# A change to a kernel

A Trainium2 kernel in Tile for eight cores. Each change is traced through the code before it is run; then its result is given, and at the end why.

## The inputs

From the reference program:

~~~python
D_MODEL = 1024
BATCH = 1
SEQ = 512
DEPTH = 1
SSD_EXPAND = 2
D_INNER = SSD_EXPAND * D_MODEL
SSD_HEAD_DIM = 64
SSD_HEADS = D_INNER // SSD_HEAD_DIM
SSD_GROUPS = 8
D_STATE = 128
SSD_CONV = 4
SSD_CHUNK = 128
SSD_CONV_DIM = D_INNER + 2 * SSD_GROUPS * D_STATE
SSD_NORM_GROUP = D_INNER // SSD_GROUPS
ATTN_WINDOWS = (128, 512, 2048)
ATTN_DILATIONS = (1, 4, 16)
ATTN_N_GROUPS = 3
ATTN_HEADS_PER_GROUP = 8
ATTN_HEAD_DIM = 64
ATTN_BLOCK = 128
ATTN_WIDTH = ATTN_N_GROUPS * ATTN_HEADS_PER_GROUP * ATTN_HEAD_DIM
ATTN_OUT = ATTN_HEADS_PER_GROUP * ATTN_HEAD_DIM
D_FF = 2816
FFN_CONV = 3
EPS = 1e-6
IN_WIDTHS = (D_INNER, SSD_CONV_DIM, SSD_HEADS, ATTN_WIDTH, ATTN_WIDTH, ATTN_WIDTH, D_MODEL, D_MODEL)
IN_SPLITS = tuple(sum(IN_WIDTHS[:i + 1]) for i in range(len(IN_WIDTHS) - 1))
D_IN_PROJ = sum(IN_WIDTHS)
kernel_name = 'hybrid_ssd_dilated_attn_block'
~~~

The reference program's inputs, by name, type and shape, before any split over the cores:

~~~text
x: bfloat16 [1, 512, 1024]
norm1_g: bfloat16 [1, 1024]
w_in: bfloat16 [1, 1024, 12832]
ssd_conv_w: bfloat16 [1, 4, 4096]
ssd_conv_b: bfloat16 [1, 4096]
dt_bias: bfloat16 [1, 32]
a_log: bfloat16 [1, 32]
d_skip: bfloat16 [1, 32]
ssd_norm_g: bfloat16 [1, 2048]
w_ssd_proj: bfloat16 [1, 2048, 1024]
q_norm_g: bfloat16 [1, 64]
k_norm_g: bfloat16 [1, 64]
w_attn_proj: bfloat16 [1, 512, 1024]
w_out: bfloat16 [1, 1024, 1024]
norm2_g: bfloat16 [1, 1024]
w_up: bfloat16 [1, 1024, 5632]
ffn_conv_w: bfloat16 [1, 3, 5632]
ffn_conv_b: bfloat16 [1, 5632]
w_down: bfloat16 [1, 2816, 1024]
~~~

## The kernel

This version passes the check below. Parts that the changes do not touch are left out, as marked.

~~~python
from concourse import mybir
import concourse.bass as bass
A = mybir.AluOpType
AF = mybir.ActivationFunctionType
AX = mybir.AxisListType
BF = mybir.dt.bfloat16
F32 = mybir.dt.float32
FH = mybir.dt.float16
G = [list(range(8))]
NEG = -1e30
EPS = 1e-6
LNEXP, EXPTANH = "natural_log_exp_and_others", "exp_and_others"
Z0, XS0, B0, C0, DT0 = 0, 2048, 4096, 5120, 6144
Q0, K0, V0, GS0, GA0 = 6176, 7712, 9248, 10784, 11808
def input_shard_spec():
    return {}
def kernel(tc, ins, outs):
    nc = tc.nc
    out = outs[0]
    w_in = ins["w_in"]
    with (
        tc.sbuf_pool(name="const", bufs=1) as cp,
# ... lines 23 to 27 left out
    ):
        _n = [0]
        def bank(shape=(128, 512), dt=F32):
            _n[0] += 1
            return pp.tile(list(shape), dt, name=f"bk{_n[0]}", tag="bk")
        def dbank(shape=(128, 1024), dt=F32):
            _n[0] += 1
            return pd.tile(list(shape), dt, name=f"db{_n[0]}", tag="db")
        ident = cp.tile([128, 128], BF, name="ident")
        identh = cp.tile([128, 128], FH, name="identh")
        ones = cp.tile([128, 128], BF, name="ones")
        onesh = cp.tile([128, 128], FH, name="onesh")
        blk = cp.tile([128, 128], BF, name="blk")
        tri = cp.tile([128, 128], BF, name="tri")
        ntri = cp.tile([128, 128], BF, name="ntri")
        maskL = cp.tile([128, 128], BF, name="maskL")
        mask7 = cp.tile([128, 7, 128], BF, name="mask7")
        maskb = cp.tile([128, 256], BF, name="maskb")
        vr1 = cp.tile([10, 128], BF, name="vr1")
        vrow = cp.tile([30, 128], BF, name="vrow")
        vrow2 = cp.tile([24, 128], BF, name="vrow2")
        vc1 = cp.tile([128, 11], F32, name="vc1")
        vcol = cp.tile([128, 30], F32, name="vcol")
        fcol = cp.tile([128, 24], F32, name="fcol")
        xoT = cp.tile([128, 8, 64], F32, name="xoT")
        epst = cp.tile([128, 1], F32, name="epst")
        wssd = wb.tile([128, 16, 1024], BF, name="wssd")
        wat = wb.tile([64, 8, 1024], BF, name="wat")
        wout = wb.tile([128, 8, 1024], BF, name="wout")
        wup = wb.tile([128, 8, 2, 352], BF, name="wup")
        gsr = cp.tile([128, 8, 64], BF, name="gsr")
        gar = cp.tile([128, 8, 64], BF, name="gar")
        yar = cp.tile([64, 8, 64], BF, name="yar")
        ys0 = cp.tile([128, 8, 64], BF, name="ys0")
        ys1 = cp.tile([128, 8, 64], BF, name="ys1")
        R_QK = 8
        R_CW, R_CB, R_NG, R_G2, R_FW, R_FB = 0, 16, 20, 22, 0, 18
        xt = wp.tile([128, 4, 1024], BF, name="xt", tag="t_xt")
        hT = wp.tile([128, 8, 512], FH, name="hT", tag="t_hT")
        wqk = wp.tile([128, 8, 6, 64], BF, name="wqk", tag="t_wqk")
        wxs = wp.tile([128, 8, 256], BF, name="wxs", tag="t_wxs")
        wBC = wp.tile([128, 2, 8, 128], BF, name="wBC", tag="t_wBC")
        wv = wp.tile([128, 8, 3, 64], BF, name="wv", tag="t_wv")
        wz = wp.tile([128, 8, 256], BF, name="wz", tag="t_wz")
        wg = wp.tile([128, 2, 8, 128], BF, name="wg", tag="t_wg")
        xo = wp.tile([64, 1024], BF, name="xo", tag="t_xo")
        junk = [wp.tile([128, 1024], BF, name=f"junk{i}", tag=f"t_j{i}") for i in range(2)]
        xns = [wp.tile([128, 1024], FH, name=f"xn{i}", tag=f"t_xn{i}") for i in range(2)]
        with tc.sbuf_pool(name="pa", bufs=1) as pa, tc.sbuf_pool(name="pa2", bufs=2) as pa2:
            gp = nc.gpsimd
            def sel(t, cmp, base, chan, step, n, fill):
                gp.affine_select(out=t, in_=t, pattern=[[step, n]], compare_op=cmp, fill=fill, base=base, channel_multiplier=chan)
            for c in range(4):
# ... lines 81 to 94 left out
            hb = pa.tile([128, 3, 4], BF, name="hb")
            cw, cb = ins["ssd_conv_w"], ins["ssd_conv_b"]
            fw, fb = ins["ffn_conv_w"], ins["ffn_conv_b"]
            def rows(dst_row, n, src):
                gp.dma_start(out=vrow[dst_row:dst_row + n, :], in_=src)
            for i, nm in enumerate(("dt_bias", "a_log", "d_skip")):
# ... lines 101 to 106 left out
            rows(R_G2, 8, ins["norm2_g"][0, :].rearrange("(k p) -> k p", p=128))
            def wl(dst, base, mul, n):
                nc.sync.dma_start(out=dst, in_=w_in[0, :, bass.ds(pid * mul + base, n)].rearrange("(k p) n -> p k n", p=128))
            wdt = pa.tile([128, 8, 4], BF, name="wdt")
# ... lines 111 to 143 left out
            Qt = [pa.tile([128, 512], FH, name=f"Qt{g}") for g in range(3)]
            K01 = pa.tile([128, 512], FH, name="K01")
            K2 = pa.tile([128, 512], FH, name="K2")
            nc.vector.memset(Qt[0][64:128, :], 0.0)
            nc.vector.memset(Qt[1][0:64, :], 0.0)
            nc.vector.memset(Qt[2][64:128, :], 0.0)
            nc.vector.memset(K2[64:128, :], 0.0)
            uc = {j: pa.tile([128, 515], FH, name=f"uc{j}") for j in (2, 3)}
            for j in uc:
                nc.vector.memset(uc[j][:, 0:3], 0.0)
            gp.memset(mask7[:], 0.0)
            gp.memset(maskb[:], 0.0)
            sel(maskb[:, 0:128], A.is_ge, 0, 1, -1, 128, NEG)
            sel(maskb[:, 128:256], A.is_ge, 0, 1, -1, 128, NEG)
            for i in range(7):
                lo, hi = ((0, 31) if i < 3 else (0, 32) if i == 3 else (1, 32))
                sel(mask7[:, i, :], A.is_ge, -lo, 1, -1, 128, NEG)
                sel(mask7[:, i, :], A.is_ge, hi, -1, 1, 128, NEG)
            def col(r, lo=0, hi=128):
                return vcol[lo:hi, r:r + 1]
            def fcl(r, lo=0, hi=128):
                return fcol[lo:hi, r:r + 1]
            nc.scalar.preload_act_table_set(LNEXP)
            def warm(n, lhsT, rhs):
                wp_ = bank()
                for i in range(n):
                    nc.tensor.matmul(wp_[:].rearrange("p (a b) -> p a b", b=rhs.shape[-1]), lhsT=lhsT, rhs=rhs, start=True, stop=True)
            warm(6, ident[:], ident[:].unsqueeze(1).to_broadcast([128, 4, 128]))
            xT = [dbank((128, 4, 512), FH), dbank((128, 4, 512), FH)]
            sss = [pa.tile([128, 2], F32, name=f"ss{c}") for c in range(4)]
            for c in range(4):
# ... lines 175 to 179 left out
                for c2 in done:
                    ss = sss[c2]
                    nc.scalar.activation(ss[:, 1:2], ss[:, 0:1], AF.Ln, bias=epst[:], scale=1.0 / 1024)
                    rs = pa2.tile([128, 1], F32, name="rs")
# ... lines 184 to 194 left out
            for k in range(8):
                if k % 4 < 2:
                    nc.vector.tensor_scalar(out=hT[:, k, :], in0=xT[k // 4][:, k % 4, :], scalar1=vc1[:, k:k + 1], scalar2=None, op0=A.mult)
                else:
                    nc.scalar.activation(hT[:, k, :], xT[k // 4][:, k % 4, :], AF.Copy, scale=vc1[:, k:k + 1])
            def proj(lhs):
                p = bank()
                for k in range(8):
                    nc.tensor.matmul(p[:], lhsT=lhs(k), rhs=hT[:, k, :], start=k == 0, stop=k == 7)
                return p
            hbf = pa.tile([128, 3, 4], F32, name="hbf")
            dcol = pa.tile([128, 2], F32, name="dcol")
            ea = pa.tile([128, 4], F32, name="ea")
            dx = pa.tile([128, 4, 4], F32, name="dx")
            du = pa.tile([128, 4, 4], F32, name="du")
            dl = pa.tile([128, 4, 4], F32, name="dl")
            dts = pa.tile([128, 4, 4], F32, name="dts")
            apos = pa.tile([128, 4, 4], F32, name="apos")
            ahi = pa.tile([128, 4, 4], BF, name="ahi")
            alo = pa.tile([128, 4, 4], BF, name="alo")
            dtps = []
            def dt_mm():
                dtp = bank()
                for c in range(4):
                    for k in range(8):
                        nc.tensor.matmul(dtp[:, c * 4:c * 4 + 4], lhsT=hT[:, k, c * 128:(c + 1) * 128], rhs=wdt[:, k, :], start=k == 0, stop=k == 7)
                dtps.append(dtp)
            def dt_ew():
# ... lines 223 to 232 left out
                nc.vector.scalar_tensor_tensor(out=dts[:], in0=dx[:], scalar=0.0, in1=dl[:], op0=A.max, op1=A.add)
                nc.vector.tensor_tensor(out=apos[:], in0=dts[:], in1=ea[:].unsqueeze(1).to_broadcast([128, 4, 4]), op=A.mult)
                nc.vector.tensor_copy(ahi[:], apos[:])
                nc.vector.tensor_tensor(out=alo[:], in0=apos[:], in1=ahi[:], op=A.subtract)
            nat = lambda ap: ap.rearrange("p (l r) -> p l r", r=4)
            res = lambda ap: ap.rearrange("p (r l) -> p l r", r=4)
            def qk_a(t):
                p = proj(lambda k: wqk[:, k, 2 * t:2 * t + 2, :].rearrange("p a b -> p (a b)"))
                sq = pa2.tile([128, 512], BF, name="sq")
                nc.scalar.activation(sq[:], p[:], AF.Square)
                sp = bank()
                nc.tensor.matmul(sp[:], lhsT=blk[:], rhs=sq[:], start=True, stop=True)
                return p, sp
            def qk_b(t, p, sp):
                lnv = pa2.tile([128, 512], F32, name="lnv")
                nc.scalar.activation(lnv[:], sp[:], AF.Ln, bias=epst[:], scale=1.0 / 64)
                rsq = lnv
                nc.scalar.activation(rsq[:], lnv[:], AF.Exp, scale=-0.5)
                dsts = (((0, 64, Qt[0], 0), (64, 128, Qt[1], 64)), ((0, 128, K01, 0),), ((0, 64, Qt[2], 0), (64, 128, K2, 0)))[t]
                for lo, hi, d, o in dsts:
                    nc.vector.scalar_tensor_tensor(
                        out=res(d[o:o + hi - lo, :]), in0=nat(p[lo:hi, :]), scalar=vc1[lo:hi, R_QK + t:R_QK + t + 1],
                        in1=nat(rsq[lo:hi, :]), op0=A.mult, op1=A.mult,
                    )
            acs = pa.tile([128, 4, 4], F32, name="acs")
            def ssd_cum():
                acsp = bank()
                nc.tensor.matmul(acsp[:, 0:16], lhsT=tri[:], rhs=ahi[:].rearrange("p c h -> p (c h)"), start=True, stop=False)
                nc.tensor.matmul(acsp[:, 0:16], lhsT=tri[:], rhs=alo[:].rearrange("p c h -> p (c h)"), start=False, stop=True)
                nc.vector.tensor_copy(acs[:].rearrange("p c h -> p (c h)"), acsp[:, 0:16])
            btot = pa.tile([128, 4, 4], F32, name="btot")
            Eb = [pa.tile([128, 2, 384], BF, name=f"E{hp}") for hp in range(2)]
            Lb = pa.tile([128, 4, 512], BF, name="Lb")
            def ssd_decay(hp):
                bc = dbank((128, 2, 512))
                for h2 in range(2):
                    h = 2 * hp + h2
                    for c in range(4):
                        cs = slice(c * 128, (c + 1) * 128)
                        nc.tensor.matmul(bc[:, h2, cs], lhsT=ahi[:, c, h:h + 1].to_broadcast([128, 128]), rhs=ntri[:], start=c == 0, stop=False, skip_group_check=True)
                        nc.tensor.matmul(bc[:, h2, cs], lhsT=alo[:, c, h:h + 1].to_broadcast([128, 128]), rhs=ntri[:], start=False, stop=c == 3, skip_group_check=True)
                nc.vector.tensor_copy(btot[:, :, 2 * hp:2 * hp + 2].rearrange("p c h -> p h c"), bc[:].rearrange("p h (c l) -> p h c l", c=4)[:, :, :, 127])
                nc.scalar.activation(Eb[hp][:], bc[:, :, 128:], AF.Exp)
                return bc
            def ssd_L(hp, bc):
                for h2 in range(2):
                    h = 2 * hp + h2
                    o = bc[:, h2, :].rearrange("p (c l) -> p c l", c=4)
                    nc.tensor.matmul(o, lhsT=tri[:], rhs=ahi[:, :, h:h + 1].to_broadcast([128, 4, 128]), start=False, stop=False, skip_group_check=True)
                    nc.tensor.matmul(o, lhsT=tri[:], rhs=alo[:, :, h:h + 1].to_broadcast([128, 4, 128]), start=False, stop=False, skip_group_check=True)
                    nc.tensor.matmul(o, lhsT=ident[:], rhs=maskL[:].unsqueeze(1).to_broadcast([128, 4, 128]), start=False, stop=True, skip_group_check=True)
                nc.scalar.activation(Lb[:, 2 * hp:2 * hp + 2, :], bc[:], AF.Exp)
            xbc = [pa.tile([128, 512], BF, name=f"xbc{j}") for j in range(4)]
            xsT, BT, CT = xbc[0:2], xbc[2], xbc[3]
            def conv_a(j):
                p = proj(lambda k: wxs[:, k, 128 * j:128 * j + 128])
                acc = pa2.tile([128, 512], F32, name="acc")
                cwc = R_CW + 4 * j
                nc.scalar.activation(acc[:], p[:], AF.Identity, bias=col(R_CB + j), scale=col(cwc + 3))
                for i in range(1, 4):
                    nc.vector.scalar_tensor_tensor(out=acc[:, i:], in0=p[:, 0:512 - i], scalar=col(cwc + 3 - i), in1=acc[:, i:], op0=A.mult, op1=A.add)
                return acc
            diag = pa.tile([128, 2, 5, 128], FH, name="diag")
            def conv_diag():
                for j in (2, 3):
                    for i in range(5):
                        gp.tensor_scalar(out=diag[:, j - 2, i, :], in0=identh[:], scalar1=col(R_CB + j if i == 4 else R_CW + 4 * j + i), scalar2=None, op0=A.mult)
            def conv_u(j):
                p = proj(lambda k: wBC[:, j - 2, k, :])
                nc.scalar.copy(uc[j][:, 3:515], p[:])
                pc = bank()
                for i in range(4):
                    nc.tensor.matmul(pc[:], lhsT=diag[:, j - 2, i, :], rhs=uc[j][:, i:i + 512], start=i == 0, stop=False)
                nc.tensor.matmul(pc[:].rearrange("p (a b) -> p a b", a=4), lhsT=diag[:, j - 2, 4, :], rhs=onesh[:].unsqueeze(1).to_broadcast([128, 4, 128]), start=False, stop=True)
                return pc
            def conv_b(j, acc):
                th = pa2.tile([128, 512], F32, name="th")
                nc.scalar.activation(th[:], acc[:], AF.Tanh)
                nc.vector.scalar_tensor_tensor(out=xbc[j][:], in0=th[:], scalar=1.0, in1=acc[:], op0=A.add, op1=A.mult)
            vs = pa.tile([128, 4, 192], BF, name="vs")
            def v_proj(hh):
                p = bank()
                for r2 in range(2):
                    r = 2 * hh + r2
                    for k in range(8):
                        nc.tensor.matmul(p[:, r2 * 192:r2 * 192 + 192], lhsT=hT[:, k, :].rearrange("p (l r) -> p r l", r=4)[:, r, :],
                                         rhs=wv[:, k, :, :].rearrange("p a b -> p (a b)"), start=k == 0, stop=k == 7)
                nc.scalar.copy(vs[:, 2 * hh:2 * hh + 2, :].rearrange("p a b -> p (a b)"), p[:, 0:384])
            CBT = pa.tile([128, 512], BF, name="CBT")
            X = pa.tile([128, 16, 64], BF, name="X")
            Bs = pa.tile([128, 3, 128], BF, name="Bs")
            CTd = [pa.tile([128, 384], BF, name=f"ctd{h}") for h in range(4)]
            prev = [None]
            def ssd_X():
                xtp = bank((128, 4, 256), BF)
                for c in range(4):
                    cs = slice(c * 128, (c + 1) * 128)
                    for j in range(2):
                        nc.tensor.transpose(xtp[:, c, j * 128:(j + 1) * 128], xsT[j][:, cs], ident[:])
                nc.vector.tensor_tensor(out=X[:], in0=xtp[:].rearrange("p c (h d) -> p (c h) d", h=4), in1=dts[:].rearrange("p c h -> p (c h)").unsqueeze(2).to_broadcast([128, 16, 64]), op=A.mult)
            def ssd_B():
                btp = bank((128, 4, 128), BF)
                for c in range(3):
                    nc.tensor.transpose(btp[:, c, :], BT[:, c * 128:(c + 1) * 128], ident[:])
                nc.scalar.copy(Bs[:], btp[:, 0:3, :])
            def ssd_CB():
                cbp = bank()
                for c in range(4):
                    cs = slice(c * 128, (c + 1) * 128)
                    nc.tensor.matmul(cbp[:, cs], lhsT=BT[:, cs], rhs=CT[:, cs], start=True, stop=True)
                nc.scalar.copy(CBT[:], cbp[:])
                for h in range(4):
                    gp.tensor_tensor(out=CTd[h][:], in0=CT[:, 128:], in1=Eb[h // 2][:, h % 2, :], op=A.mult)
                for h in range(4):
                    nc.vector.tensor_tensor(out=Lb[:, h, :], in0=Lb[:, h, :], in1=CBT[:], op=A.mult)
            dec = pa.tile([128, 4, 4], F32, name="dec")
            cdec = pa.tile([128, 4, 4], F32, name="cdec")
            def ssd_dec():
                nc.vector.tensor_tensor(out=dec[:], in0=btot[:], in1=acs[:], op=A.add)
                nc.scalar.activation(dec[:], dec[:], AF.Exp)
                nc.scalar.activation(cdec[:], btot[:], AF.Exp)
            def ssd_states():
                Xd = pa.tile([128, 12, 64], BF, name="Xd")
                nc.vector.tensor_tensor(out=Xd[:], in0=X[:, 0:12, :], in1=dec[:, 0:3, :].rearrange("p c h -> p (c h)").unsqueeze(2).to_broadcast([128, 12, 64]), op=A.mult)
                stp = [bank(), bank()]
                for c in range(3):
                    nc.tensor.matmul(stp[c // 2][:, (c % 2) * 256:(c % 2) * 256 + 256], lhsT=Bs[:, c, :], rhs=Xd[:, 4 * c:4 * c + 4, :].rearrange("p h d -> p (h d)"), start=True, stop=True)
                Pf = None
                for c in range(1, 4):
                    src = stp[(c - 1) // 2][:, ((c - 1) % 2) * 256:((c - 1) % 2) * 256 + 256]
                    P = pa.tile([128, 256], BF, name=f"P{c}")
                    if c == 1:
                        nc.vector.tensor_copy(P[:], src)
                    else:
                        pm = pa.tile([128, 4, 64], F32, name=f"pm{c}")
                        nc.vector.tensor_tensor(out=pm[:], in0=Pf.rearrange("p (h d) -> p h d", h=4), in1=cdec[:, c - 1, :].unsqueeze(2).to_broadcast([128, 4, 64]), op=A.mult)
                        Pn = pa.tile([128, 256], F32, name=f"Pf{c}")
                        nc.vector.tensor_tensor(out=Pn[:], in0=pm[:].rearrange("p h d -> p (h d)"), in1=src, op=A.add)
                        gp.tensor_copy(P[:], Pn[:])
                        src = Pn[:]
                    Pf = src
                    prev.append(P)
            def ssd_y(j):
                yp = bank()
                for c in range(4):
                    cs = slice(c * 128, (c + 1) * 128)
                    for h2 in range(2):
                        h = 2 * j + h2
                        o = yp[64 * h2:64 * h2 + 64, cs]
                        nc.tensor.matmul(o, lhsT=X[:, 4 * c + h, :], rhs=Lb[:, h, cs], start=True, stop=c == 0)
                        if c:
                            nc.tensor.matmul(o, lhsT=prev[c][:, h * 64:h * 64 + 64], rhs=CTd[h][:, (c - 1) * 128:c * 128], start=False, stop=True)
                return yp
            sz = [pa.tile([128, 512], BF, name=f"sz{j}") for j in range(2)]
            gates = [pa.tile([128, 512], BF, name=f"gt{j}") for j in range(2)]
            def z_proj(j):
                p = proj(lambda k: wz[:, k, j * 128:(j + 1) * 128])
                th = pa2.tile([128, 512], F32, name="th")
                nc.scalar.activation(th[:], p[:], AF.Tanh, scale=0.5)
                nc.vector.scalar_tensor_tensor(out=sz[j][:], in0=th[:], scalar=1.0, in1=p[:], op0=A.add, op1=A.mult)
            def g_proj(j):
                p = proj(lambda k: wg[:, j, k, :])
                th = pa2.tile([128, 512], BF, name="thg")
                nc.scalar.activation(th[:], p[:], AF.Tanh, scale=0.5)
                nc.vector.tensor_scalar(out=gates[j][:], in0=th[:], scalar1=0.5, scalar2=0.5, op0=A.mult, op1=A.add)
            yaT = pa.tile([64, 512], BF, name="yaT")
            def att_s(r):
                rsl = slice(r * 128, (r + 1) * 128)
                sc = dbank()
                nc.tensor.matmul(sc[:, 0:512], lhsT=Qt[0][:, rsl], rhs=K01[:], start=True, stop=False)
                nc.tensor.matmul(sc[:, 0:512], lhsT=ident[:], rhs=mask7[:, 3 - r:7 - r, :].rearrange("p a b -> p (a b)"), start=False, stop=True)
                nc.tensor.matmul(sc[:, 512:640], lhsT=Qt[1][:, rsl], rhs=K01[:, rsl], start=True, stop=False, skip_group_check=True)
                nc.tensor.matmul(sc[:, 640:768], lhsT=Qt[2][:, rsl], rhs=K2[:, rsl], start=False, stop=False, skip_group_check=True)
                nc.tensor.matmul(sc[:, 512:768], lhsT=ident[:], rhs=maskb[:], start=False, stop=True, skip_group_check=True)
                nm = pa2.tile([128, 1], F32, name="nm")
                nc.vector.tensor_reduce(out=nm[:], in_=sc[:, 0:768], axis=AX.X, op=A.max, negate=True)
                return sc, nm
            def att_e(r, sc, nm):
                pr = pa2.tile([128, 768], BF, name="pr")
                den = pa2.tile([128, 1], F32, name="den")
                nc.scalar.activation(pr[:], sc[:, 0:768], AF.Exp, bias=nm[:], accum_out=den[:])
                rden = pa2.tile([128, 1], F32, name="rden")
                nc.vector.reciprocal(rden[:], den[:])
                dg = pa2.tile([128, 128], BF, name="dg")
                nc.vector.tensor_scalar(out=dg[:], in0=ident[:], scalar1=rden[:, 0:1], scalar2=None, op0=A.mult)
                return pr, dg
            def att_o(r, pr, dg):
                ptp = dbank()
                for i in range(6):
                    nc.tensor.matmul(ptp[:, i * 128:(i + 1) * 128], lhsT=pr[:, i * 128:(i + 1) * 128], rhs=dg[:], start=True, stop=True)
                pT = pa2.tile([128, 768], BF, name="pT")
                nc.scalar.copy(pT[:, 0:512], ptp[:, 0:512])
                nc.vector.tensor_copy(pT[:, 512:768], ptp[:, 512:768])
                o = ptp[0:64, 768:896]
                for i in range(6):
                    kr, g = (i, 0) if i < 4 else (r, i - 3)
                    nc.tensor.matmul(o, lhsT=vs[:, kr, g * 64:g * 64 + 64], rhs=pT[:, i * 128:(i + 1) * 128], start=i == 0, stop=i == 5)
                nc.vector.tensor_copy(yaT[:].rearrange("p (l r) -> p r l", r=4)[:, r, :], o)
            def ssd_gate(yT):
                y2, sqs = [], []
                for j in range(2):
                    yg = pa2.tile([128, 512], BF, name="yg", tag="thg")
                    nc.vector.scalar_tensor_tensor(out=yg[:], in0=xsT[j][:], scalar=dcol[:, j:j + 1], in1=yT[j][:], op0=A.mult, op1=A.add)
                    y = pa.tile([128, 512], BF, name=f"y2{j}")
                    nc.vector.tensor_tensor(out=y[:], in0=yg[:], in1=sz[j][:], op=A.mult)
                    s = pa2.tile([128, 512], BF, name="sqy", tag="sq")
                    nc.scalar.activation(s[:], y[:], AF.Square)
                    y2.append(y)
                    sqs.append(s)
                return y2, sqs
            def ssd_norm(y2, sqs):
                sp = bank()
                for j in range(2):
                    nc.tensor.matmul(sp[:], lhsT=ones[:], rhs=sqs[j][:], start=j == 0, stop=j == 1)
                lnv = pa2.tile([128, 512], F32, name="lnv")
                nc.scalar.activation(lnv[:], sp[:], AF.Ln, bias=epst[:], scale=0.25 / 256)
                rsq = lnv
                nc.scalar.activation(rsq[:], lnv[:], AF.Exp, scale=-0.5)
                yn = []
                for j in range(2):
                    y = pa.tile([128, 512], BF, name=f"yn{j}")
                    nc.vector.scalar_tensor_tensor(out=y[:], in0=y2[j][:], scalar=col(R_NG + j), in1=rsq[:], op0=A.mult, op1=A.mult)
                    yn.append(y)
                return yn
# ... lines 457 to 484 left out
            m4 = pa.tile([128, 32, 4], BF, name="m4")
# ... lines 486 to 488 left out
            m4s = pa.tile([128, 128], F32, name="m4s")
            nc.vector.tensor_scalar(out=m4s[:], in0=m4p[:, 0:128], scalar1=-1.0, scalar2=-NEG, op0=A.add, op1=A.mult)
            nc.vector.tensor_tensor(out=maskb[:, 128:256], in0=maskb[:, 128:256], in1=m4s[:], op=A.min)
            nc.scalar.preload_act_table_set(EXPTANH)
# ... lines 493 to 502 left out
            z_proj(0)
# ... lines 504 to 509 left out
            z_proj(1)
# ... lines 511 to 513 left out
            g_proj(0)
            pd_[2] = att_e(2, *sc[2])
            yT = [ssd_y(0), ssd_y(1)]
            att_o(1, *pd_[1])
            sc[3] = att_s(3)
            g_proj(1)
            nc.scalar.preload_act_table_set(LNEXP)
            pd_[3] = att_e(3, *sc[3])
            gn = ssd_gate(yT)
            att_o(2, *pd_[2])
            yn = ssd_norm(*gn)
            att_o(3, *pd_[3])
# ... lines 526 to 536 left out
            for tag, n in (("t_xt", 4), ("t_j0", 1), ("t_j1", 1), ("t_xn0", 1), ("t_xn1", 1), ("t_wqk", 3), ("t_wxs", 2), ("t_wBC", 2), ("t_xo", 1), ("t_wv", 1), ("t_wz", 2)):
                first = 24 - len(chunks)
                wt = wp.tile([128, n, 1024], BF, name=f"wd{first}", tag=tag)
# ... lines 540 to 551 left out
            with tc.collective(replica_groups=G, shared_outs=[gsr[:], gar[:], yar[:], ys0[:], ys1[:]], sems=5) as cc:
                for sem, dst, src in zip(cc.sems, (gsr, gar, ys0, ys1, yar), (gates[0], gates[1], yn[0], yn[1], yaT)):
                    n = cc.remote_dma_broadcast_einops(dst[:], src[:], remote_sem=sem, rearrange="R p (S f) -> S p R f")
                    cc.wait_inc(sem, n, acquire=[dst[:]])
        with tc.sbuf_pool(name="pc", bufs=1, reuse_waits="tile") as pc, tc.sbuf_pool(name="pc2", bufs=2, reuse_waits="tile") as pc2:
            pat = bank((128, 8, 64))
            for m in range(8):
                for k in range(8):
                    nc.tensor.matmul(pat[:, m, :], lhsT=wat[:, k, m * 128:(m + 1) * 128], rhs=yar[:, k, :], start=k == 0, stop=k == 7)
            wdl = pc.tile([96, 5, 1024], BF, name="wdl")
            nc.sync.dma_start(out=wdl[:], in_=ins["w_down"][0, :, :].rearrange("(r q) n -> q r n", q=352)[256:352, 3:8, :])
            for r in range(3, 8):
                wdc[2, r] = wdl[:, r - 3, :]
            ma = pc.tile([128, 8, 64], F32, name="ma")
            nc.vector.tensor_tensor(out=ma[:], in0=pat[:], in1=gar[:], op=A.mult)
            pss = [bank((128, 4, 64)), bank((128, 4, 64))]
            ms = pc.tile([128, 8, 64], F32, name="ms")
            mg = pc.tile([128, 8, 64], BF, name="mg")
            for m in range(8):
                for j in range(2):
                    for k in range(8):
                        nc.tensor.matmul(pss[m // 4][:, m % 4, :], lhsT=wssd[:, 2 * k + j, m * 128:(m + 1) * 128], rhs=(ys0, ys1)[j][:, k, :], start=j == 0 and k == 0, stop=j == 1 and k == 7)
                if m % 4 == 3:
                    mh = slice(m - 3, m + 1)
                    nc.vector.tensor_tensor(out=ms[:, mh, :], in0=pss[m // 4][:], in1=gsr[:, mh, :], op=A.mult)
                    nc.vector.tensor_tensor(out=mg[:, mh, :], in0=ma[:, mh, :], in1=ms[:, mh, :], op=A.add)
# ... lines 578 to 582 left out
            x1T = pc.tile([128, 8, 64], F32, name="x1T")
            x1g = pc.tile([128, 8, 64], F32, name="x1g")
            sqx = pc.tile([128, 8, 64], BF, name="sqx")
            x1b = pc.tile([128, 8, 64], BF, name="x1b")
# ... lines 587 to 594 left out
            lnx = pc.tile([128, 64], F32, name="lnx")
            nc.scalar.activation(lnx[:], sp[:], AF.Ln, bias=epst[:], scale=1.0 / 1024)
            rsx = pc.tile([128, 64], F32, name="rsx")
            nc.scalar.activation(rsx[:], lnx[:], AF.Exp, scale=-0.5)
            h2 = [pc.tile([128, 2, 64], BF, name=f"h2{i}") for i in range(4)]
            h2r = [pc.tile([128, 8, 2, 64], BF, name=f"h2r{i}") for i in range(4)]
# ... lines 601 to 603 left out
            with tc.collective(replica_groups=G, shared_outs=[t[:] for t in h2r], sems=4) as cc:
                for i in range(4):
                    n = cc.remote_dma_broadcast_einops(h2r[i][:], h2[i][:], remote_sem=cc.sems[i], repeat="R p k f -> S p R k f")
                    cc.wait_inc(cc.sems[i], n, acquire=[h2r[i][:]])
            nc.scalar.preload_act_table_set(EXPTANH)
            fo = [bank((128, 256)), bank((128, 256))]
# ... lines 610 to 612 left out
            ar = [pc.tile([96 if t == 2 else 128, 8, 64], BF, name=f"ar{t}") for t in range(3)]
            acts = []
            for t in range(3):
# ... lines 616 to 622 left out
                for hf in range(2):
                    p = ups[hf]
                    acc = pc2.tile([128, 512], F32, name=f"facc{hf}")
                    fwc = R_FW + 3 * (3 * hf + t)
                    nc.scalar.activation(acc[0:n, :], p[0:n, :], AF.Identity, bias=fcl(R_FB + 3 * hf + t, 0, n), scale=fcl(fwc + 2, 0, n))
                    for i in range(1, 3):
                        nc.vector.scalar_tensor_tensor(out=acc[0:n, i:], in0=p[0:n, 0:512 - i], scalar=fcl(fwc + 2 - i, 0, n), in1=acc[0:n, i:], op0=A.mult, op1=A.add)
                    cv.append(acc)
                th = pc2.tile([128, 512], F32, name="fth")
                nc.scalar.activation(th[0:n, :], cv[0][0:n, :], AF.Tanh)
                sg = pc2.tile([128, 512], F32, name="fsg")
                nc.vector.scalar_tensor_tensor(out=sg[0:n, :], in0=th[0:n, :], scalar=1.0, in1=cv[0][0:n, :], op0=A.add, op1=A.mult)
                a = pc.tile([n, 512], BF, name=f"act{t}")
                nc.vector.tensor_tensor(out=a[:], in0=sg[0:n, :], in1=cv[1][0:n, :], op=A.mult)
                acts.append(a)
            with tc.collective(replica_groups=G, shared_outs=[t[:] for t in ar], sems=3) as cc:
                for t in range(3):
                    n = cc.remote_dma_broadcast_einops(ar[t][:], acts[t][:], remote_sem=cc.sems[t], rearrange="R p (S f) -> S p R f")
                    cc.wait_inc(cc.sems[t], n, acquire=[ar[t][:]])
            fob = [pc.tile([128, 256], BF, name=f"fob{c}") for c in range(2)]
            fall = [pc.tile([128, 8, 256], BF, name=f"fall{c}") for c in range(2)]
# ... lines 644 to 652 left out
            with tc.collective(replica_groups=G, shared_outs=[t[:] for t in fall], sems=2) as cc:
                for c in range(2):
                    n = cc.remote_dma_broadcast_einops(fall[c][:], fob[c][:], remote_sem=cc.sems[c], repeat="R p f -> S p R f")
                    cc.wait_inc(cc.sems[c], n, acquire=[fall[c][:]])
            for c in range(2):
                for q in range(2):
# ... lines 659 to 661 left out
~~~

## The check

Each version is built for the chip and then run in the instruction-level simulator with its race detector on. The run must end, and the outputs must be finite and agree with the reference within bounds. A version can fail by a data race, a semaphore race, a deadlock, NaN or inf, wrong values, a read of memory that it has not written, or a refusal by the build. The simulator fills memory that was never written with NaN and refuses most reads of bytes that still belong to an earlier tile. Tile gives a tile its slot at its first write; tiles of one tag take their slots in the order in which the code first writes them, while other ready work may be reordered; a deadlock over slots is found when the kernel is built.

## Change 1, to the kernel above

~~~diff
--- before.py
+++ after.py
@@ -38,11 +38,10 @@
         ones = cp.tile([128, 128], BF, name="ones")
         onesh = cp.tile([128, 128], FH, name="onesh")
         blk = cp.tile([128, 128], BF, name="blk")
-        tri = cp.tile([128, 128], BF, name="tri")
-        ntri = cp.tile([128, 128], BF, name="ntri")
+        tri = cp.tile([128, 128], FH, name="tri")
+        ntri = cp.tile([128, 128], FH, name="ntri")
         maskL = cp.tile([128, 128], BF, name="maskL")
-        mask7 = cp.tile([128, 7, 128], BF, name="mask7")
-        maskb = cp.tile([128, 256], BF, name="maskb")
+        maskr = cp.tile([128, 4, 768], BF, name="maskr")
         vr1 = cp.tile([10, 128], BF, name="vr1")
         vrow = cp.tile([30, 128], BF, name="vrow")
         vrow2 = cp.tile([24, 128], BF, name="vrow2")
@@ -142,8 +141,8 @@
             nc.vector.memset(vrow2[:], 0.0)
             nc.vector.tensor_scalar(out=ntri[:], in0=tri[:], scalar1=-1.0, scalar2=None, op0=A.mult)
             Qt = [pa.tile([128, 512], FH, name=f"Qt{g}") for g in range(3)]
-            K01 = pa.tile([128, 512], FH, name="K01")
-            K2 = pa.tile([128, 512], FH, name="K2")
+            K01 = pa.tile([128, 512], FH, name="K01", tag="kg0")
+            K2 = pa.tile([128, 512], FH, name="K2", tag="kg1")
             nc.vector.memset(Qt[0][64:128, :], 0.0)
             nc.vector.memset(Qt[1][0:64, :], 0.0)
             nc.vector.memset(Qt[2][64:128, :], 0.0)
@@ -151,6 +150,8 @@
             uc = {j: pa.tile([128, 515], FH, name=f"uc{j}") for j in (2, 3)}
             for j in uc:
                 nc.vector.memset(uc[j][:, 0:3], 0.0)
+            mask7 = wp.tile([128, 7, 128], BF, name="mask7", tag="t_j0")
+            maskb = wp.tile([128, 256], BF, name="maskb", tag="t_j1")
             gp.memset(mask7[:], 0.0)
             gp.memset(maskb[:], 0.0)
             sel(maskb[:, 0:128], A.is_ge, 0, 1, -1, 128, NEG)
@@ -210,8 +211,7 @@
             dl = pa.tile([128, 4, 4], F32, name="dl")
             dts = pa.tile([128, 4, 4], F32, name="dts")
             apos = pa.tile([128, 4, 4], F32, name="apos")
-            ahi = pa.tile([128, 4, 4], BF, name="ahi")
-            alo = pa.tile([128, 4, 4], BF, name="alo")
+            ahi = pa.tile([128, 4, 4], FH, name="ahi")
             dtps = []
             def dt_mm():
                 dtp = bank()
@@ -232,8 +232,7 @@
                 nc.scalar.activation(dl[:], du[:], AF.Ln, bias=1.0)
                 nc.vector.scalar_tensor_tensor(out=dts[:], in0=dx[:], scalar=0.0, in1=dl[:], op0=A.max, op1=A.add)
                 nc.vector.tensor_tensor(out=apos[:], in0=dts[:], in1=ea[:].unsqueeze(1).to_broadcast([128, 4, 4]), op=A.mult)
-                nc.vector.tensor_copy(ahi[:], apos[:])
-                nc.vector.tensor_tensor(out=alo[:], in0=apos[:], in1=ahi[:], op=A.subtract)
+                nc.vector.tensor_scalar(out=ahi[:], in0=apos[:], scalar1=60000.0, scalar2=None, op0=A.min)
             nat = lambda ap: ap.rearrange("p (l r) -> p l r", r=4)
             res = lambda ap: ap.rearrange("p (r l) -> p l r", r=4)
             def qk_a(t):
@@ -257,8 +256,7 @@
             acs = pa.tile([128, 4, 4], F32, name="acs")
             def ssd_cum():
                 acsp = bank()
-                nc.tensor.matmul(acsp[:, 0:16], lhsT=tri[:], rhs=ahi[:].rearrange("p c h -> p (c h)"), start=True, stop=False)
-                nc.tensor.matmul(acsp[:, 0:16], lhsT=tri[:], rhs=alo[:].rearrange("p c h -> p (c h)"), start=False, stop=True)
+                nc.tensor.matmul(acsp[:, 0:16], lhsT=tri[:], rhs=ahi[:].rearrange("p c h -> p (c h)"), start=True, stop=True)
                 nc.vector.tensor_copy(acs[:].rearrange("p c h -> p (c h)"), acsp[:, 0:16])
             btot = pa.tile([128, 4, 4], F32, name="btot")
             Eb = [pa.tile([128, 2, 384], BF, name=f"E{hp}") for hp in range(2)]
@@ -269,8 +267,7 @@
                     h = 2 * hp + h2
                     for c in range(4):
                         cs = slice(c * 128, (c + 1) * 128)
-                        nc.tensor.matmul(bc[:, h2, cs], lhsT=ahi[:, c, h:h + 1].to_broadcast([128, 128]), rhs=ntri[:], start=c == 0, stop=False, skip_group_check=True)
-                        nc.tensor.matmul(bc[:, h2, cs], lhsT=alo[:, c, h:h + 1].to_broadcast([128, 128]), rhs=ntri[:], start=False, stop=c == 3, skip_group_check=True)
+                        nc.tensor.matmul(bc[:, h2, cs], lhsT=ahi[:, c, h:h + 1].to_broadcast([128, 128]), rhs=ntri[:], start=c == 0, stop=c == 3, skip_group_check=True)
                 nc.vector.tensor_copy(btot[:, :, 2 * hp:2 * hp + 2].rearrange("p c h -> p h c"), bc[:].rearrange("p h (c l) -> p h c l", c=4)[:, :, :, 127])
                 nc.scalar.activation(Eb[hp][:], bc[:, :, 128:], AF.Exp)
                 return bc
@@ -279,7 +276,6 @@
                     h = 2 * hp + h2
                     o = bc[:, h2, :].rearrange("p (c l) -> p c l", c=4)
                     nc.tensor.matmul(o, lhsT=tri[:], rhs=ahi[:, :, h:h + 1].to_broadcast([128, 4, 128]), start=False, stop=False, skip_group_check=True)
-                    nc.tensor.matmul(o, lhsT=tri[:], rhs=alo[:, :, h:h + 1].to_broadcast([128, 4, 128]), start=False, stop=False, skip_group_check=True)
                     nc.tensor.matmul(o, lhsT=ident[:], rhs=maskL[:].unsqueeze(1).to_broadcast([128, 4, 128]), start=False, stop=True, skip_group_check=True)
                 nc.scalar.activation(Lb[:, 2 * hp:2 * hp + 2, :], bc[:], AF.Exp)
             xbc = [pa.tile([128, 512], BF, name=f"xbc{j}") for j in range(4)]
@@ -321,7 +317,6 @@
             CBT = pa.tile([128, 512], BF, name="CBT")
             X = pa.tile([128, 16, 64], BF, name="X")
             Bs = pa.tile([128, 3, 128], BF, name="Bs")
-            CTd = [pa.tile([128, 384], BF, name=f"ctd{h}") for h in range(4)]
             prev = [None]
             def ssd_X():
                 xtp = bank((128, 4, 256), BF)
@@ -342,7 +337,7 @@
                     nc.tensor.matmul(cbp[:, cs], lhsT=BT[:, cs], rhs=CT[:, cs], start=True, stop=True)
                 nc.scalar.copy(CBT[:], cbp[:])
                 for h in range(4):
-                    gp.tensor_tensor(out=CTd[h][:], in0=CT[:, 128:], in1=Eb[h // 2][:, h % 2, :], op=A.mult)
+                    gp.tensor_tensor(out=Eb[h // 2][:, h % 2, :], in0=CT[:, 128:], in1=Eb[h // 2][:, h % 2, :], op=A.mult)
                 for h in range(4):
                     nc.vector.tensor_tensor(out=Lb[:, h, :], in0=Lb[:, h, :], in1=CBT[:], op=A.mult)
             dec = pa.tile([128, 4, 4], F32, name="dec")
@@ -381,10 +376,10 @@
                         o = yp[64 * h2:64 * h2 + 64, cs]
                         nc.tensor.matmul(o, lhsT=X[:, 4 * c + h, :], rhs=Lb[:, h, cs], start=True, stop=c == 0)
                         if c:
-                            nc.tensor.matmul(o, lhsT=prev[c][:, h * 64:h * 64 + 64], rhs=CTd[h][:, (c - 1) * 128:c * 128], start=False, stop=True)
+                            nc.tensor.matmul(o, lhsT=prev[c][:, h * 64:h * 64 + 64], rhs=Eb[h // 2][:, h % 2, (c - 1) * 128:c * 128], start=False, stop=True)
                 return yp
             sz = [pa.tile([128, 512], BF, name=f"sz{j}") for j in range(2)]
-            gates = [pa.tile([128, 512], BF, name=f"gt{j}") for j in range(2)]
+            gates = []
             def z_proj(j):
                 p = proj(lambda k: wz[:, k, j * 128:(j + 1) * 128])
                 th = pa2.tile([128, 512], F32, name="th")
@@ -394,23 +389,22 @@
                 p = proj(lambda k: wg[:, j, k, :])
                 th = pa2.tile([128, 512], BF, name="thg")
                 nc.scalar.activation(th[:], p[:], AF.Tanh, scale=0.5)
+                gates.append(pa.tile([128, 512], BF, name=f"gt{j}", tag=f"kg{j}"))
                 nc.vector.tensor_scalar(out=gates[j][:], in0=th[:], scalar1=0.5, scalar2=0.5, op0=A.mult, op1=A.add)
             yaT = pa.tile([64, 512], BF, name="yaT")
             def att_s(r):
                 rsl = slice(r * 128, (r + 1) * 128)
                 sc = dbank()
-                nc.tensor.matmul(sc[:, 0:512], lhsT=Qt[0][:, rsl], rhs=K01[:], start=True, stop=False)
-                nc.tensor.matmul(sc[:, 0:512], lhsT=ident[:], rhs=mask7[:, 3 - r:7 - r, :].rearrange("p a b -> p (a b)"), start=False, stop=True)
+                nc.tensor.matmul(sc[:, 0:512], lhsT=Qt[0][:, rsl], rhs=K01[:], start=True, stop=True)
                 nc.tensor.matmul(sc[:, 512:640], lhsT=Qt[1][:, rsl], rhs=K01[:, rsl], start=True, stop=False, skip_group_check=True)
-                nc.tensor.matmul(sc[:, 640:768], lhsT=Qt[2][:, rsl], rhs=K2[:, rsl], start=False, stop=False, skip_group_check=True)
-                nc.tensor.matmul(sc[:, 512:768], lhsT=ident[:], rhs=maskb[:], start=False, stop=True, skip_group_check=True)
+                nc.tensor.matmul(sc[:, 640:768], lhsT=Qt[2][:, rsl], rhs=K2[:, rsl], start=False, stop=True, skip_group_check=True)
                 nm = pa2.tile([128, 1], F32, name="nm")
-                nc.vector.tensor_reduce(out=nm[:], in_=sc[:, 0:768], axis=AX.X, op=A.max, negate=True)
+                nc.vector.tensor_tensor_reduce(out=sc[:, 0:768], in0=sc[:, 0:768], in1=maskr[:, r, :], scale=-1.0, scalar=3e38, op0=A.add, op1=A.min, accum_out=nm[:])
                 return sc, nm
             def att_e(r, sc, nm):
                 pr = pa2.tile([128, 768], BF, name="pr")
                 den = pa2.tile([128, 1], F32, name="den")
-                nc.scalar.activation(pr[:], sc[:, 0:768], AF.Exp, bias=nm[:], accum_out=den[:])
+                nc.scalar.activation(pr[:], sc[:, 0:768], AF.Exp, bias=nm[:], scale=-1.0, accum_out=den[:])
                 rden = pa2.tile([128, 1], F32, name="rden")
                 nc.vector.reciprocal(rden[:], den[:])
                 dg = pa2.tile([128, 128], BF, name="dg")
@@ -489,6 +483,9 @@
             m4s = pa.tile([128, 128], F32, name="m4s")
             nc.vector.tensor_scalar(out=m4s[:], in0=m4p[:, 0:128], scalar1=-1.0, scalar2=-NEG, op0=A.add, op1=A.mult)
             nc.vector.tensor_tensor(out=maskb[:, 128:256], in0=maskb[:, 128:256], in1=m4s[:], op=A.min)
+            for r in range(4):
+                nc.vector.tensor_copy(maskr[:, r, 0:512], mask7[:, 3 - r:7 - r, :].rearrange("p a b -> p (a b)"))
+                nc.vector.tensor_copy(maskr[:, r, 512:768], maskb[:])
             nc.scalar.preload_act_table_set(EXPTANH)
             sc, pd_ = [None] * 4, [None] * 4
             conv_b(0, a0)
@@ -500,29 +497,31 @@
             ssd_X()
             pd_[0] = att_e(0, *sc[0])
             sc[1] = att_s(1)
-            z_proj(0)
             conv_b(3, a3)
             ssd_B()
             pd_[1] = att_e(1, *sc[1])
             v_proj(0)
             ssd_CB()
             v_proj(1)
-            z_proj(1)
+            z_proj(0)
             ssd_states()
             att_o(0, *pd_[0])
             sc[2] = att_s(2)
-            g_proj(0)
+            z_proj(1)
+            yT = [ssd_y(0), ssd_y(1)]
             pd_[2] = att_e(2, *sc[2])
-            yT = [ssd_y(0), ssd_y(1)]
+            nc.scalar.preload_act_table_set(LNEXP)
+            gn = ssd_gate(yT)
             att_o(1, *pd_[1])
             sc[3] = att_s(3)
+            yn = ssd_norm(*gn)
+            pd_[3] = att_e(3, *sc[3])
+            att_o(2, *pd_[2])
+            att_o(3, *pd_[3])
+            nc.scalar.preload_act_table_set(EXPTANH)
+            g_proj(0)
             g_proj(1)
             nc.scalar.preload_act_table_set(LNEXP)
-            pd_[3] = att_e(3, *sc[3])
-            gn = ssd_gate(yT)
-            att_o(2, *pd_[2])
-            yn = ssd_norm(*gn)
-            att_o(3, *pd_[3])
             vp2 = bank((128, 24), BF)
             nc.tensor.transpose(vp2[:], vrow2[:], ident[0:24, 0:24])
             nc.vector.tensor_copy(fcol[:], vp2[:])
@@ -550,31 +549,32 @@
                     nc.sync.dma_start(out=wt[0:q, i:i + m, :], in_=ins["w_down"][0, :, :].rearrange("(r q) n -> q r n", q=352)[128 * t:128 * t + q, r:r + m, :])
                     i += m
             with tc.collective(replica_groups=G, shared_outs=[gsr[:], gar[:], yar[:], ys0[:], ys1[:]], sems=5) as cc:
-                for sem, dst, src in zip(cc.sems, (gsr, gar, ys0, ys1, yar), (gates[0], gates[1], yn[0], yn[1], yaT)):
+                for sem, dst, src in zip(cc.sems, (ys0, ys1, yar, gsr, gar), (yn[0], yn[1], yaT, gates[0], gates[1])):
                     n = cc.remote_dma_broadcast_einops(dst[:], src[:], remote_sem=sem, rearrange="R p (S f) -> S p R f")
                     cc.wait_inc(sem, n, acquire=[dst[:]])
         with tc.sbuf_pool(name="pc", bufs=1, reuse_waits="tile") as pc, tc.sbuf_pool(name="pc2", bufs=2, reuse_waits="tile") as pc2:
-            pat = bank((128, 8, 64))
+            pss = bank((128, 8, 64))
+            for m in range(8):
+                for j in range(2):
+                    for k in range(8):
+                        nc.tensor.matmul(pss[:, m, :], lhsT=wssd[:, 2 * k + j, m * 128:(m + 1) * 128], rhs=(ys0, ys1)[j][:, k, :], start=j == 0 and k == 0, stop=j == 1 and k == 7)
+            ms = pc.tile([128, 8, 64], F32, name="ms")
+            nc.vector.tensor_tensor(out=ms[:], in0=pss[:], in1=gsr[:], op=A.mult)
+            pat = [bank((128, 4, 64)), bank((128, 4, 64))]
+            ma = pc.tile([128, 8, 64], F32, name="ma")
+            mg = pc.tile([128, 8, 64], BF, name="mg")
             for m in range(8):
                 for k in range(8):
-                    nc.tensor.matmul(pat[:, m, :], lhsT=wat[:, k, m * 128:(m + 1) * 128], rhs=yar[:, k, :], start=k == 0, stop=k == 7)
+                    nc.tensor.matmul(pat[m // 4][:, m % 4, :], lhsT=wat[:, k, m * 128:(m + 1) * 128], rhs=yar[:, k, :], start=k == 0, stop=k == 7)
+                if m % 4 == 3:
+                    mh = slice(m - 3, m + 1)
+                    nc.vector.tensor_tensor(out=ma[:, mh, :], in0=pat[m // 4][:], in1=gar[:, mh, :], op=A.mult)
+                    nc.vector.tensor_tensor(out=mg[:, mh, :], in0=ma[:, mh, :], in1=ms[:, mh, :], op=A.add)
             wdl = pc.tile([96, 5, 1024], BF, name="wdl")
+            nc.vector.tensor_copy(wdl[0:1, 0, 0:1], ms[0:1, 0, 0:1])
             nc.sync.dma_start(out=wdl[:], in_=ins["w_down"][0, :, :].rearrange("(r q) n -> q r n", q=352)[256:352, 3:8, :])
             for r in range(3, 8):
                 wdc[2, r] = wdl[:, r - 3, :]
-            ma = pc.tile([128, 8, 64], F32, name="ma")
-            nc.vector.tensor_tensor(out=ma[:], in0=pat[:], in1=gar[:], op=A.mult)
-            pss = [bank((128, 4, 64)), bank((128, 4, 64))]
-            ms = pc.tile([128, 8, 64], F32, name="ms")
-            mg = pc.tile([128, 8, 64], BF, name="mg")
-            for m in range(8):
-                for j in range(2):
-                    for k in range(8):
-                        nc.tensor.matmul(pss[m // 4][:, m % 4, :], lhsT=wssd[:, 2 * k + j, m * 128:(m + 1) * 128], rhs=(ys0, ys1)[j][:, k, :], start=j == 0 and k == 0, stop=j == 1 and k == 7)
-                if m % 4 == 3:
-                    mh = slice(m - 3, m + 1)
-                    nc.vector.tensor_tensor(out=ms[:, mh, :], in0=pss[m // 4][:], in1=gsr[:, mh, :], op=A.mult)
-                    nc.vector.tensor_tensor(out=mg[:, mh, :], in0=ma[:, mh, :], in1=ms[:, mh, :], op=A.add)
             po = [bank((128, 4, 64)), bank((128, 4, 64))]
             for kh in range(2):
                 for m in range(8):
@@ -601,6 +601,7 @@
             for i in range(4):
                 nc.vector.tensor_tensor(out=h2[i][:], in0=x1g[:, 2 * i:2 * i + 2, :], in1=rsx[:].unsqueeze(1).to_broadcast([128, 2, 64]), op=A.mult)
             nc.vector.tensor_copy(x1b[:], x1T[:])
+            warm(8, ident[:], sqx[:])
             with tc.collective(replica_groups=G, shared_outs=[t[:] for t in h2r], sems=4) as cc:
                 for i in range(4):
                     n = cc.remote_dma_broadcast_einops(h2r[i][:], h2[i][:], remote_sem=cc.sems[i], repeat="R p k f -> S p R k f")
@@ -625,13 +626,18 @@
                     acc = pc2.tile([128, 512], F32, name=f"facc{hf}")
                     fwc = R_FW + 3 * (3 * hf + t)
                     nc.scalar.activation(acc[0:n, :], p[0:n, :], AF.Identity, bias=fcl(R_FB + 3 * hf + t, 0, n), scale=fcl(fwc + 2, 0, n))
-                    for i in range(1, 3):
-                        nc.vector.scalar_tensor_tensor(out=acc[0:n, i:], in0=p[0:n, 0:512 - i], scalar=fcl(fwc + 2 - i, 0, n), in1=acc[0:n, i:], op0=A.mult, op1=A.add)
-                    cv.append(acc)
-                th = pc2.tile([128, 512], F32, name="fth")
-                nc.scalar.activation(th[0:n, :], cv[0][0:n, :], AF.Tanh)
-                sg = pc2.tile([128, 512], F32, name="fsg")
-                nc.vector.scalar_tensor_tensor(out=sg[0:n, :], in0=th[0:n, :], scalar=1.0, in1=cv[0][0:n, :], op0=A.add, op1=A.mult)
+                    nc.vector.scalar_tensor_tensor(out=acc[0:n, 1:], in0=p[0:n, 0:511], scalar=fcl(fwc + 1, 0, n), in1=acc[0:n, 1:], op0=A.mult, op1=A.add)
+                    dst = acc
+                    if hf == 1:
+                        dst = pc2.tile([128, 512], BF, name="fval")
+                        gp.tensor_copy(dst[0:n, 0:2], acc[0:n, 0:2])
+                    nc.vector.scalar_tensor_tensor(out=dst[0:n, 2:], in0=p[0:n, 0:510], scalar=fcl(fwc, 0, n), in1=acc[0:n, 2:], op0=A.mult, op1=A.add)
+                    cv.append(dst)
+                    if hf == 0:
+                        th = pc2.tile([128, 512], F32, name="fth")
+                        nc.scalar.activation(th[0:n, :], acc[0:n, :], AF.Tanh)
+                        sg = pc2.tile([128, 512], BF, name="fsg")
+                        nc.vector.scalar_tensor_tensor(out=sg[0:n, :], in0=th[0:n, :], scalar=1.0, in1=acc[0:n, :], op0=A.add, op1=A.mult)
                 a = pc.tile([n, 512], BF, name=f"act{t}")
                 nc.vector.tensor_tensor(out=a[:], in0=sg[0:n, :], in1=cv[1][0:n, :], op=A.mult)
                 acts.append(a)
~~~

### Trace

1. The hunks, in order.
   - Constants: `tri` and `ntri` become FH. `mask7` and `maskb` leave `cp`, and `maskr` [128, 4, 768] BF (6144 bytes per partition) arrives.
   - `K01` and `K2` take tags `kg0` and `kg1`.
   - `mask7` and `maskb` are now allocated from `wp` under tags `t_j0` and `t_j1`, ahead of their memsets.
   - `ahi` becomes FH and `alo` goes, as does its `dt_ew` subtract. `ssd_cum`, `ssd_decay` and `ssd_L` lose one matmul per pair.
   - `CTd` goes; its products overwrite `Eb`, and `ssd_y` reads `Eb`.
   - `gates` are made in `g_proj` on `kg0`/`kg1`.
   - `att_s` drops the mask matmuls for a `tensor_tensor_reduce` on `sc`; `att_e` gains `scale=-1.0`.
   - Eight copies per core fill `maskr` from `mask7` and `maskb`.
   - Phase calls are reordered, and so are the five broadcasts.
   - `pss`/`pat` swap order and bank layout; `wdl` gets a one-element copy before its DMA.
   - `warm(8, ident[:], sqx[:])` is added.
   - FFN: `fval`, and `sg` in BF.

2. `tri`/`ntri`/`ahi` in FH. In `ssd_decay`, the matmul pairs `ahi` FH with `ntri` FH; in `ssd_L`, `tri` FH with `ahi` FH; in `ssd_cum`, the same. `ident` and `maskL` remain BF as a pair. Only the accumulation is shared, and that is fp32 in PSUM. Is a start flag lost? For each `h2` (one 2 KiB bank) c=0 has `start=True`, which clears the bank's bits; c=1..3 overwrite columns whose bits are clear; `ssd_L` then adds. That matches the written-bit rule in the Trainium skill's PSUM page. Fp16 keeps 11 significant bits of each step, a relative error near 2^-12, and `scalar1=60000.0` with `A.min` keeps infinity out. The sum over 128 entries stays close. `dt_ew` is partly left out, but the changed line is printed.

3. `Eb` in place. `gp.tensor_tensor(out=Eb[h // 2][:, h % 2, :], in0=CT[:, 128:], in1=Eb[...])` reads and writes the same elements in SBUF, legal for GpSimd. h=0 touches `Eb[0][:,0]`, h=3 touches `Eb[1][:,1]`; no half is multiplied twice. `ssd_y` reads columns (c-1)*128 to c*128 for c=1..3, all inside 384. Closed.

4. `K01`/`gates`. `K01` is written in `qk_b(1)` and last read by `att_s(3)`; `gates[0]` is first written by `g_proj(0)`, now after `att_o(3)`. Both are 1024 bytes. The code order is K then gate, and no K reader depends on a gate. Closed.

5. The attention sign. Does the minimum give the intended bias? The output is -(score + mask), and the running minimum from 3e38 is -max. `att_e` then computes exp(-1 * (-(s+m)) + nm) = exp(s+m-max). One input is PSUM (`sc`) and one is SBUF (`maskr`), within the one-PSUM-tensor limit. With the mask matmul gone, the 640:768 matmul has `start=False` onto columns whose bits the 512:640 matmul cleared, so it overwrites. For r=0 `mask7[:, 3:7]` and for r=3 `mask7[:, 0:4]` fill 512 columns, as before.

6. `mask7` and `maskb` in the junk slots. Existing users of the tags include `junk = [wp.tile([128, 1024], BF, name=f"junk{i}", tag=f"t_j{i}") for i in range(2)]`, 2048 bytes each; `mask7` needs 1792 and `maskb` 512, so size is fine. Which tile is first written first? `gp.memset(mask7[:], 0.0)` and `gp.memset(maskb[:], 0.0)` stand before `nc.scalar.preload_act_table_set(LNEXP)`, before `warm(6, ...)` and before `sss = [...]`. The loop after `sss` fills `ss[:, 0:1]`, which `activation(ss[:, 1:2], ss[:, 0:1], AF.Ln, ..., scale=1.0 / 1024)` then reads; the writing lines are left out. A sum of squares with a discarded elementwise output is what a tile called `junk` of width 1024 serves, and its accumulator `sss` does not exist any earlier. On that reading the masks come first and `junk` second on each tag.

7. Does `wp` have a second slot? The pool line is left out. One copy of its tags is about 51 KiB (`xt` 8, `hT` 8, `wqk` 6, `wxs`, `wBC`, `wz`, `wg` 4 each, `wv` 3, `xo` 2, `junk` 4, `xns` 4). The `wb` weights are about 75 KiB (32+16+16+11), and `pa`, `pa2` and `cp` hold several tens more, so two copies would press well past the 208 KiB that remain on trn2. The later loop `for tag, n in (("t_xt", 4), ("t_j0", 1), ...)` also recycles each tag for `wd` tiles. One slot per tag is what the printed lines indicate.

8. When are the masks freed? `mask7` is last read by `nc.vector.tensor_copy(maskr[:, r, 0:512], mask7[...])`. That copy depends on nothing but the mask, so it could be pulled forward and `t_j0` could drain. `maskb` is different: `nc.vector.tensor_copy(maskr[:, r, 512:768], maskb[:])` follows `tensor_tensor(out=maskb[:, 128:256], ..., in1=m4s[:], op=A.min)`, and `m4s` comes from `m4p[:, 0:128]`, a matmul result in PSUM made after lines 457-484.

9. Can `m4p` be written while `junk1` waits? PSUM tiles share the tags `bk` and `db`, first written in code order. Ahead of `m4p` on `db` stand the two `xT` tiles, written from the normalised x, and on `bk` the projections, which need `hT`. `hT` needs `xT`, `xT` needs the scale `rs`, and `rs` needs `ss`, whose producer writes `junk`. If `m4p` is a `bank()` or a `dbank()`, the cycle is: `junk1` waits for `maskb`'s release; that waits for the `maskr` copies; those wait for `m4p`; that waits for earlier PSUM tiles; those wait for `hT`; that waits for the square into `junk1`. No reordering of ready work breaks it. Before the change the masks lived in `cp`, so no such edge existed.

10. The remaining places. `pss` holds eight 64-column groups run one after another in one bank; each start clears only bits of finished groups. `pat[m // 4]` is read once its four groups are complete. The `wdl` element is written from `ms[0:1, 0, 0:1]` and then overwritten by the DMA, a write-after-write that Tile orders. `warm` with `sqx` splits 512 columns as 8 by 64, and nothing reads its bank. `fval` columns 0:2 come from `acc` after the 1-tap pass, columns 2: from the last pass, so all 512 are written before `a`. `gp.tensor_copy` there stays in SBUF. The tables: LNEXP is loaded ahead of `ssd_norm`, EXPTANH ahead of the two `g_proj`.

11. Weighing. Arithmetic, start flags and the phase order hold. The one fault is the slot cycle on `t_j1`: the mask takes the slot ahead of `junk`, yet its last reader sits downstream of the normalisation that needs `junk`. It would be met on every schedule, when the kernel is built. The open part is in left-out lines, 81-94 and 175-179 among them: if some earlier left-out line wrote `junk` and no later one did, the slots would be free and the version would run. The forecast is a deadlock over slots.

Verdict before the run: it deadlocks (chance of passing: 27 in 100).

### Result

The version deadlocked.

~~~text
concourse.bass_interp.DeadlockException: Deadlock detected!
Tile junk1_147 (needed by I-311, InstTensorScalarPtr from kernel.py::179) is waiting for a slot of tag 't_j1' of pool 'wp' (bufs=1); all of that tag's slots are held by maskb_233.
Tile wd0_969 (needed by I-970, InstDMACopy from kernel.py::549) is waiting for a slot of tag 't_xt' of pool 'wp' (bufs=1); all of that tag's slots are held by xt_137.
Tile wd4_971 (needed by I-972, InstDMACopy from kernel.py::549) is waiting for a slot of tag 't_j0' of pool 'wp' (bufs=1); all of that tag's slots are held by junk0_146.
Tile wd6_975 (needed by I-976, InstDMACopy from kernel.py::549) is waiting for a slot of tag 't_xn0' of pool 'wp' (bufs=1); all of that tag's slots are held by xn0_148.
Tile wd8_979 (needed by I-980, InstDMACopy from kernel.py::549) is waiting for a slot of tag 't_wqk' of pool 'wp' (bufs=1); all of that tag's slots are held by wqk_139.
Tile wd11_981 (needed by I-982, InstDMACopy from kernel.py::549) is waiting for a slot of tag 't_wxs' of pool 'wp' (bufs=1); all of that tag's slots are held by wxs_140.
Tile wd13_983 (needed by I-984, InstDMACopy from kernel.py::549) is waiting for a slot of tag 't_wBC' of pool 'wp' (bufs=1); all of that tag's slots are held by wBC_141.
Tile wd15_985 (needed by I-986, InstDMACopy from kernel.py::549) is waiting for a slot of tag 't_xo' of pool 'wp' (bufs=1); all of that tag's slots are held by xo_145.
Tile wd16_987 (needed by I-988, InstDMACopy from kernel.py::549) is waiting for a slot of tag 't_wv' of pool 'wp' (bufs=1); all of that tag's slots are held by wv_142.
Tile wd17_989 (needed by I-990, InstDMACopy from kernel.py::549) is waiting for a slot of tag 't_wz' of pool 'wp' (bufs=1); all of that tag's slots are held by wz_143.
If the tiles on a line above must be live at the same time, raise bufs= for their tag or give some of them another tag.
[cut]
~~~

## Trying a fix

Step 9 already found this cycle. The message's first line confirms it: `junk1_147`, needed by I-311 at line 179, waits for `t_j1` (bufs=1), held by `maskb_233`. The `wd` lines follow from it; the end is cut. `maskb` needs a slot that normalisation does not wait for.

~~~diff
--- before.py
+++ after.py
@@ -152,5 +152,5 @@
                 nc.vector.memset(uc[j][:, 0:3], 0.0)
             mask7 = wp.tile([128, 7, 128], BF, name="mask7", tag="t_j0")
-            maskb = wp.tile([128, 256], BF, name="maskb", tag="t_j1")
+            maskb = pa.tile([128, 256], BF, name="maskb")
             gp.memset(mask7[:], 0.0)
             gp.memset(maskb[:], 0.0)
~~~

With its own slot in `pa`, `maskb` may wait for `m4p` while `junk1` takes `t_j1`. `mask7` stays: the message shows `junk0_146` holding `t_j0`, so that slot was passed on. Space is the new risk, yet 512 bytes come after `CTd` gave back 3072 and the gates 2048, against 3840 net for the constants. Faults hidden behind the deadlock remain possible, in fp16 accuracy or left-out users of `tri`; a pass is likelier. Chance of passing: 77 in 100.

The patched version passed the check.

The run confirms that giving `maskb` its own slot ends the deadlock; the patched version was not run on a chip. The patch cures the fault and adds no order. It gives up only the sharing of `junk1`'s slot, for 512 bytes. "The message's first line confirms it" says too much: the line shows waiter and holder, while the way through `m4p` is step 9's guess at left-out lines.

## Why change 1 failed

The rule comes from the check's text: tiles of one tag are first written in code order, so on a one-slot tag the later tile waits until the earlier is released. If the earlier tile's last reader needs what the later tile's phase produces, no reordering of ready work helps. Before change 1 both masks were tiles of `cp`, outside these tags, so no such wait existed.

On a chip. The build stops while the instructions are being ordered, so no program exists and nothing reaches a chip.

The trace in hindsight. Steps 6 to 9 decided it, and the cause is the right one. Two statements are false. Step 7: the loop "also recycles each tag for `wd` tiles"; it lists 11 of the 13 tags, without `t_hT` and `t_wg`. Step 2: "a relative error near 2^-12"; with 11 significant bits rounding goes up to 2^-11.

The single slot (step 7) and `maskb` ahead of `junk1` on `t_j1` (step 6) rested on left-out lines; the message confirms both. That `m4p` is a matmul result in a `bk` or `db` tile (steps 8 and 9) remains a guess. Step 8's remark that `t_j0` could drain fits `junk0_146` as its holder. No second fault was named, and the patched version passed with the other hunks in place.

To carry over. When a tile is moved onto a one-slot tag it shares with a tile of another phase, compare the places of their first writes in the code, then trace whether the first tile's last reader needs anything the second tile's phase produces.
